# A change to a kernel

A Trainium2 kernel in raw Bass. Each change is traced through the code before it is run; then its result is given, and at the end why.

## The inputs

From the reference program:

~~~python
D_MODEL = 1024
BATCH = 1
SEQ = 256
DEPTH = 2
DEC_BATCH = 1
DEC_SEQ = 64
PAST_LEN = 512
CHUNK = 64
N_A_LAYERS = DEPTH // 2
N_B_LAYERS = DEPTH - N_A_LAYERS
N_DENSE = (DEPTH + 1) // 2
N_MOE = DEPTH // 2
GDN_HEADS = 8
GDN_DK = 128
GDN_DV = 128
GDN_QK_W = GDN_HEADS * GDN_DK
GDN_V_W = GDN_HEADS * GDN_DV
GDN_CONV_DIM = 2 * GDN_QK_W + GDN_V_W
GDN_IN_W = GDN_CONV_DIM + GDN_V_W + 2 * GDN_HEADS
CONV_W = 4
FOX_HEADS = 16
FOX_HEAD_DIM = D_MODEL // FOX_HEADS
FOX_W = FOX_HEADS * FOX_HEAD_DIM
KV_PROJ_W = 2 * FOX_W + FOX_HEADS
Q_BLOCK = 128
D_FF = 2816
N_EXPERTS = 8
TOP_K = 2
D_FF_EXPERT = 2816
NORM_EPS = 1e-6
kernel_name = "yoco_gdn_fox_stream_step"
~~~

The reference program's inputs, by name, type and shape:

~~~text
x_prompt: float32 [1, 256, 1024]
x_sample: float32 [1, 64, 1024]
c_prompt: float32 [1, 1024]
c_sample: float32 [1, 1024]
cache_k: float32 [1, 512, 16, 64]
cache_v: float32 [1, 512, 16, 64]
cache_logf: float32 [1, 512, 16]
state_delta: float32 [1, 1, 8, 128, 128]
state_conv: float32 [1, 1, 3, 3072]
ada_w: float32 [2, 1024, 6144]
ada_b: float32 [2, 6144]
pre_mix_g: float32 [2, 1024]
post_mix_g: float32 [2, 1024]
pre_ffn_g: float32 [2, 1024]
post_ffn_g: float32 [2, 1024]
gdn_w_in: float32 [1, 1024, 4112]
gdn_conv_w: float32 [1, 4, 3072]
gdn_a_log: float32 [1, 8]
gdn_dt_bias: float32 [1, 8]
gdn_o_gain: float32 [1, 128]
gdn_w_out: float32 [1, 1024, 1024]
kv_norm_g: float32 [1024]
kv_ada_w: float32 [1024, 2048]
kv_ada_b: float32 [2048]
kv_w: float32 [1024, 2064]
kv_b_f: float32 [16]
fox_w_q: float32 [1, 1024, 1024]
fox_w_o: float32 [1, 1024, 1024]
ffn_w_gate: float32 [1, 1024, 2816]
ffn_w_up: float32 [1, 1024, 2816]
ffn_w_down: float32 [1, 2816, 1024]
moe_router_w: float32 [1, 1024, 8]
moe_router_b: float32 [1, 8]
moe_w_gate: float32 [1, 8, 1024, 2816]
moe_w_up: float32 [1, 8, 1024, 2816]
moe_w_down: float32 [1, 8, 2816, 1024]
~~~

## The kernel

This version passes the check below. Parts that the changes do not touch are left out, as marked.

~~~python
import numpy as np
import concourse.bass as bass
import concourse.mybir as mybir
from concourse.alu_op_type import AluOpType as ALU
from contextlib import ExitStack
F32 = mybir.dt.float32
F32R = mybir.dt.float32r
I32 = mybir.dt.int32
U32 = mybir.dt.uint32
ACT = mybir.ActivationFunctionType
AX = mybir.AxisListType
P = 128
D = 1024
KT = D // P
TP, TS = 256, 64
T = TP + TS
STREAMS = ((0, TP), (TP, TS))
TOKEN_TILES = ((0, 128), (128, 128), (256, 64))
PAST = 512
CHUNK = 64
NCH = T // CHUNK
H, DK = 8, 128
QKV_T = 3 * H
GDN_IN = 4 * D + 2 * H
CONV = 4
FH, FD = 16, 64
# ... lines 27 to 30 left out
SLAB = 2048
RAW = 6
# ... lines 33 to 39 stand in the diff
    def __init__(self, sem):
        self.sem, self.n = sem, 0
    def on(self, eng):
        def run(ins):
            ins.then_inc(self.sem, 1)
            self.n += 1
            eng.wait_ge(self.sem, self.n)
        return run
def hbm_inputs(nc, arrays):
    return {name: nc.dram_tensor(f"in_{name}", a.shape, F32, kind="ExternalInput").ap() for name, a in arrays.items()}
def hbm_outputs(nc):
    out, order = {}, []
    shapes = {"y": (D,), "k": (FH, FD), "v": (FH, FD), "logf": (FH,)}
    for s, n in enumerate((TP, TS)):
        for name in ("y", "k", "v", "logf", "delta", "conv"):
            shape = (1, 1, H, DK, DK) if name == "delta" else (1, 1, CONV - 1, QKV_T * P) if name == "conv" else \
                (1, n) + shapes[name]
            out.setdefault(name, []).append(nc.dram_tensor(f"out_{name}{s}", shape, F32, kind="ExternalOutput").ap())
# ... lines 58 to 61 left out
UP_SLABS, DOWN_SLABS = 2 * sum(KT * n // SLAB for _, n in CHUNKS), FF // 256
EXPERT_SLABS = UP_SLABS + DOWN_SLABS
ROUND_SLABS = NE * EXPERT_SLABS
def up_slabs():
    slabs = []
    for c, (c0, n) in enumerate(CHUNKS):
# ... lines 68 to 72 left out
UP = up_slabs()
def moe_parts(i, e, j):
    if j < UP_SLABS:
        _, name, k0, kts, c0, n = UP[j]
# ... lines 77 to 80 left out
def slab_list(i):
    slabs, first = [], {}
    def cols(w, c0, n, kts=KT, k0=0):
        return w.rearrange("(k p) n -> p k n", p=P)[:, k0:k0 + kts, c0:c0 + n]
    def full(name, w, c0, c1):
# ... lines 86 to 102 stand in the diff
        slabs.append([(0, 128, KT, cols(i["ffn_w_gate"][0], f * P, P)),
                      (128, 128, KT, cols(i["ffn_w_up"][0], f * P, P))])
    first["ffn_down"] = len(slabs)
    for c in range(0, D, 256):
        for k0, nk in ((0, 8), (8, 8), (16, 6)):
            slabs.append([(0, 256, nk, cols(i["ffn_w_down"][0], c, 256, nk, k0))])
# ... lines 109 to 130 stand in the diff
        self.ident = sb("ident", [P, P])
        self.eps = sb("eps", [P, 1])
        self.ones = sb("ones", [P, P])
        self.tri_incl = sb("tri_incl", [P, P])
        self.tri_strict = sb("tri_strict", [P, P])
        self.mod = sb("mod", [P, 2 * N_ADA + 2 * KT, 2])
        self.vec_b = sb("vec_b", [P, 89])
# ... lines 138 to 142 left out
        self.ps = [ctx.enter_context(nc.psum_tensor(f"bank{b}", [P, 512], F32)) for b in range(8)]
        self.raw_full = [self.sem(f"raw_full{s}") for s in range(RAW)]
# ... lines 145 to 150 stand in the diff
        self.pool_chain = Serial(self.sem("pool_chain"))
        self.norm_sems = [self.sem(f"norm_{n}") for n in ("squared", "part", "logs", "rstd", "added", "scaled")]
        self.norm_parts = [self.sem("norm_hi"), self.sem("norm_lo")]
        self.scaled_count = self.square_count = self.stat_count = self.added_count = self.norm_part_uses = 0
        self.stores = [self.sem("stores")]
        self.n_store = [0]
        self.GAINS = {"pre_mix": 0, "post_mix": 16, "pre_ffn": 32, "post_ffn": 48, "kv": 64}
    def sb(self, name, shape, dt=F32):
# ... lines 159 to 164 stand in the diff
        if n >= len(self.slabs):
            return
        if n >= RAW:
            sp.wait_ge(self.raw_split, n - RAW + 1)
        for words, cols, kts, src in self.slabs[n]:
            width = sum(part[1] for part in self.slabs[n])
            sp.dma_start(self.slab_view(self.raw, n % RAW, words, cols, kts, width), src).then_inc(self.raw_full[n % RAW], 16)
# ... lines 172 to 175 left out
    def split_hi(self, act, n):
        words = self.used(n)
        act.wait_ge(self.raw_full[n % RAW], self.full_count(n))
        if n >= SPL:
            act.wait_ge(self.split_read, n - SPL + 1)
        act.activation(self.w_hi[:, n % SPL, 0:words], self.raw[:, n % RAW, 0:words], ACT.Copy).then_inc(self.hi_ready, 1)
    def split_lo(self, dve, n):
        words = self.used(n)
        dve.wait_ge(self.raw_full[n % RAW], self.full_count(n))
        dve.wait_ge(self.hi_ready, n + 1)
# ... lines 186 to 256 stand in the diff
        return pe.matmul(out, w_lo, x_hi, start=False, stop=stop)
    def store(self, eng, q, dst, src):
        eng.dma_start(dst, src).then_inc(self.stores[q], 16)
# ... lines 260 to 268 left out
def setup_phase(k):
    nc, i = k.nc, k.i
    with nc.sbuf_tensor("x_tok", [P, 3, D], F32) as x_tok, \
            nc.sbuf_tensor("rows_a", [112, P], F32) as rows_a, \
            nc.sbuf_tensor("rows_b", [89, P], F32) as rows_b, \
# ... lines 274 to 281 stand in the diff
        for t in range(2):
# ... lines 283 to 304 left out
        for t, (t0, nt) in enumerate(TOKEN_TILES):
            for half in range(2):
                ins = [x_tok[0:nt, t, (4 * half + q) * P:(4 * half + q + 1) * P] for q in range(4)]
                turns.append((ins, nt, k.xT[:, 4 * half:4 * half + 4, t0:t0 + nt]))
        turns.append(([rows_a[:]], 112, k.vec_a[:].unsqueeze(1)))
        turns.append(([rows_b[:]], 89, k.vec_b[:].unsqueeze(1)))
# ... lines 311 to 316 stand in the diff
        def _(pool):
            run = k.pool_chain.on(pool)
            pool.memset(k.ones[:], 1.0)
# ... lines 320 to 327 left out
            pool.affine_select(out=k.tri_strict[:], in_=k.tri_strict[:], compare_op=ALU.is_gt, fill=0.0, base=0,
                               pattern=[[1, P]], channel_multiplier=-1).then_inc(const_ready, 1)
        @block.tensor
        def _(pe):
            pe.wait_ge(const_ready, 1)
            pe.wait_ge(small_in, all_in)
            for n, (ins, width, _) in enumerate(turns):
                if n >= 8:
                    pe.wait_ge(copied, n - 7)
                for q, src in enumerate(ins):
                    last = pe.transpose(k.ps[n % 8][:, q * width:(q + 1) * width], src,
                                        k.ident[0:src.shape[0], 0:src.shape[0]])
                last.then_inc(turned, 1)
        @block.scalar
        def _(act):
# ... lines 343 to 383 stand in the diff
    with ExitStack() as mem:
        rstd = known if known is not None else mem.enter_context(nc.sbuf_tensor(f"rstd{name}", [P, T], F32))
        tmp = sq = (mem.enter_context(nc.sbuf_tensor(f"sq{name}", [P, T], F32))[:], k.y_flat[:, KT * T:KT * T + T])
        block = mem.enter_context(nc.Block())
        squared, part, logs, rstd_ready, added, scaled = k.norm_sems
# ... lines 389 to 413 left out
        def _(pe):
            if known is None:
                for kt in range(KT):
                    pe.wait_ge(squared, squares0 + kt + 1)
                    pe.matmul(k.ps[7][:, 0:T], k.ones[:], sq[kt % 2], start=(kt == 0),
                              stop=(kt == KT - 1)).then_inc(part, 1)
# ... lines 420 to 445 left out
def plain_norm_phase(k, src, gain, scale, shift, h32, name, rstd):
    nc = k.nc
    with nc.sbuf_tensor(f"tmp{name}", [P, 4, T], F32) as tmp, nc.semaphore(f"scaled{name}") as scaled, \
# ... lines 449 to 462 left out
        def _(act):
            for kt in range(KT):
                act.wait_ge(scaled, kt + 1)
                for s, (c0, n) in enumerate(STREAMS):
                    last = act.activation(h32[:, kt, c0:c0 + n], tmp[:, kt % 4, c0:c0 + n], ACT.Identity,
                                          bias=shift[:, kt, s:s + 1])
                last.then_inc(moved, 1)
# ... lines 470 to 474 left out
        squared, part, logs, rstd_ready, added, scaled = k.norm_sems
# ... lines 476 to 498 left out
        def _(pe):
            for j in range(n_squares):
                pe.wait_ge(squared, squares0 + j + 1)
                pe.matmul(k.ps[7 - j // KT][:, 0:T], k.ones[:], sq[:, j % 2, :], start=(j % KT == 0),
                          stop=(j % KT == KT - 1)).then_inc(part, 1)
# ... lines 504 to 524 left out
        w_hi = k.slab_view(k.w_hi, m % SPL, 0, 256, n_k[g], 256)
        w_lo = k.slab_view(k.w_lo, m % SPL, 0, 256, n_k[g], 256)
        for half in range(2):
# ... lines 528 to 537 left out
    nc, n0, n_slabs = k.nc, k.first["w_in"], 16
# ... lines 539 to 544 left out
        def _(sp):
            for n in range(n0, n0 + n_slabs):
                k.load(sp, n + RAW)
        @block.tensor
        def _(pe):
            def bank_free(tile):
                if tile - 6 >= QKV_T:
                    pe.wait_ge(z_ready, tile - 5 - QKV_T)
                elif tile >= 6:
                    pe.wait_ge(xp_ready, tile - 5)
            dense_tiles(k, pe, n0, n_slabs, [KT], h_hi, h_lo, k.ps[0:6], bank_free)
# ... lines 556 to 622 left out
        def _(pe):
            for c in range(NCH):
                for kt in range(KT):
                    last = pe.matmul(psum[:, c, :], h32[:, kt, c * CHUNK:(c + 1) * CHUNK], k.wba[:, kt, :],
                                     start=(kt == 0), stop=(kt == KT - 1))
            last.then_inc(ba_done, 1)
# ... lines 629 to 671 left out
        def _(pe):
            for j in range(pieces):
                pe.wait_ge(squared, j + 1)
                if j >= 4:
                    pe.wait_ge(logs, j - 3)
                pe.matmul(k.ps[j % 4][:], k.ones[:], sq[:, j % 2, :], start=True, stop=True).then_inc(summed, 1)
        @block.vector
        def _(dve):
            for j in range(pieces):
                dve.wait_ge(root, j + 1)
                x = flat[:, j * 512:(j + 1) * 512]
                dve.scalar_tensor_tensor(x, x, DK ** -0.5 if j < pieces // 2 else 1.0, inv[:, j, :], ALU.mult, ALU.mult)
# ... lines 684 to 699 left out
def delta_order():
    pe, dve, act = [], [], []
    state = [("ks", "rhs", None), ("vnew", None, "vnew"), ("out", None, "out"), ("state", "state", None)]
    def add(c, n):
# ... lines 704 to 720 left out
def delta_phase(k, qkv, beta, g, oT):
    nc, i, o = k.nc, k.i, k.o
# ... lines 723 to 729 stand in the diff
        def sem(name):
            return mem.enter_context(nc.semaphore(name))
# ... lines 732 to 748 left out
        block = mem.enter_context(nc.Block())
# ... lines 750 to 754 left out
        def wide(bank):
            return bank[0:CHUNK].rearrange("p (h n) -> p h n", h=4)
        def pair(lo_bank, hi_bank, h):
            return (lo_bank, hi_bank)[h // 4][0:CHUNK, (h % 4) * DK:(h % 4 + 1) * DK]
        def chunk(c):
            cols = slice(c * CHUNK, (c + 1) * CHUNK)
# ... lines 761 to 763 left out
            return q, key, v, y, vb, kt, qkv[0:CHUNK, 2 * H:3 * H, cols]
# ... lines 765 to 773 stand in the diff
        @block.tensor
        def _(pe):
# ... lines 776 to 803 left out
            for c in range(NCH):
# ... lines 805 to 808 left out
                    pe.wait_ge(dve_step, at(DVE, c - 2, "state"))
# ... lines 810 to 816 stand in the diff
                for h in range(H):
# ... lines 818 to 833 left out
                for n in levels:
                    pe.wait_ge(lb_step, len(LEVELS) * c + n + 1)
                    for half, hs in halves:
# ... lines 837 to 839 left out
                            last = pe.matmul(heads(b[3 + h // 4])[:, h, :], lbs[n % 2][:, h, :], x[:, h, :], start=True, stop=True)
# ... lines 841 to 847 stand in the diff
                        for h in range(hs.start, hs.stop):
                            pe.matmul(bank[:, h % 4, :], y[:, h, :], pm[:, h, :], start=True, stop=True)
                        for h in range(hs.start, hs.stop):
                            last = pe.matmul(bank[:, 4 + h % 4, :], pm[:, h, :], y[:, h, :], start=True, stop=True)
# ... lines 852 to 858 stand in the diff
            run = k.dve_chain.on(dve)
# ... lines 860 to 862 left out
            ident = k.ident[0:CHUNK, 0:CHUNK].unsqueeze(1).to_broadcast([CHUNK, H, CHUNK])
# ... lines 864 to 884 left out
            for c in range(NCH):
# ... lines 886 to 889 left out
                dve.tensor_tensor(bg[:], ident, over(beta[:, c, :]), ALU.mult).then_inc(dve_step, 1)
# ... lines 891 to 893 left out
                run(dve.tensor_tensor(et[:], heads(b[1]), over(gc[:, c, :]), ALU.subtract))
                dve.tensor_tensor(tail[:], heads(b[1])[:, :, CHUNK - 1], gc[:, c, :], ALU.subtract)
# ... lines 896 to 902 stand in the diff
                run(dve.tensor_tensor(lt[:], heads(b[3]), et[:], ALU.mult))
# ... lines 904 to 907 left out
                dve.tensor_tensor(y, ident, y, ALU.subtract).then_inc(dve_step, 1)
# ... lines 909 to 919 left out
                for n in levels:
                    for j, (half, hs) in enumerate(halves):
                        dve.wait_ge(pe_step, at(PE, c, f"xy{n}{half}"))
                        dve.wait_ge(dve_step, at(DVE, c, f"xy{n - 1}{half}" if n else "y0"))
                        dve.tensor_tensor(x[:, hs, :], x[:, hs, :], heads(b[5 + j])[:, 0:4, :], ALU.subtract)
                        dve.tensor_tensor(y[:, hs, :], y[:, hs, :], heads(b[5 + j])[:, 4:8, :],
# ... lines 926 to 949 stand in the diff
                _, _, _, _, vb, _, _ = chunk(c)
# ... lines 951 to 955 left out
                elif n == 2:
                    act.wait_ge(pe_step, at(PE, c, "out"))
                    act.activation(oT[:, :, c * CHUNK:(c + 1) * CHUNK], heads(b[7], P), ACT.Copy).then_inc(act_step, 1)
            for c in range(NCH):
                act.wait_ge(pe_step, at(PE, c, "rows"))
# ... lines 961 to 967 stand in the diff
                act.wait_ge(pe_step, at(PE, c, "turn_y"))
                act.wait_ge(dve_step, at(DVE, c, "decayed"))
                act.activation(x, heads(b[3]), ACT.Copy).then_inc(act_step, 1)
                for n in levels:
                    for j, (half, hs) in enumerate(halves):
                        act.wait_ge(pe_step, at(PE, c, f"p{n}{half}"))
# ... lines 974 to 983 stand in the diff
    with nc.sbuf_tensor("row_out", [6, QKV_T * P], F32) as row_out, nc.semaphore("rows_turned") as turned, \
            nc.semaphore("rows_out") as copied, nc.Block() as block:
        @block.tensor
        def _(pe):
            for q in range(QKV_T // 4):
                for j in range(4):
                    last = pe.transpose(k.ps[1 + q][0:6, j * P:(j + 1) * P], last_rows[:, 4 * q + j, :], k.ident[:])
                last.then_inc(turned, 1)
        @block.vector
        def _(dve):
            for q in range(QKV_T // 4):
                dve.wait_ge(turned, q + 1)
                dve.tensor_copy(row_out[:, q * 512:(q + 1) * 512], k.ps[1 + q][0:6, :]).then_inc(copied, 1)
        @block.sync
        def _(sp):
            sp.wait_ge(copied, QKV_T // 4)
            for s in range(2):
                k.store(sp, 0, o["conv"][s][0, 0], row_out[3 * s:3 * s + 3, :])
            sp.wait_ge(k.stores[0], k.n_store[0])
def gated_norm_phase(k, oT, z_silu, hi, lo):
# ... lines 1004 to 1007 left out
    with nc.sbuf_tensor("o_sq", [P, 2, 512], F32) as sq, nc.sbuf_tensor("o_inv", [P, pieces, 512], F32) as inv, \
            nc.semaphore("o_squared") as squared, nc.semaphore("o_summed") as summed, \
            nc.semaphore("o_inverse") as inverse, nc.semaphore("o_root") as root, nc.semaphore("o_scaled") as scaled, \
            nc.semaphore("o_hi") as hi_done, nc.semaphore("o_lo") as lo_done, nc.Block() as block:
# ... lines 1012 to 1027 left out
        def _(pe):
            for j in range(pieces):
                pe.wait_ge(squared, j + 1)
                pe.matmul(k.ps[1 + j][:], k.ones[:], sq[:, j % 2, :], start=True, stop=True).then_inc(summed, 1)
# ... lines 1032 to 1046 left out
def copy_phase(k, n0, n_slabs, n_k, x_hi, x_lo, dst, name, scale=1.0):
    nc = k.nc
    groups = n_slabs // len(n_k)
    with nc.semaphore(f"emptied_{name}") as emptied, nc.Block() as block:
        @block.sync
        def _(sp):
            for n in range(n0, n0 + n_slabs):
                k.load(sp, n + RAW)
        @block.tensor
        def _(pe):
            def bank_free(tile):
                if tile >= 6:
                    pe.wait_ge(emptied, tile - 5)
            dense_tiles(k, pe, n0, n_slabs, n_k, x_hi, x_lo, k.ps[0:6], bank_free)
# ... lines 1061 to 1073 left out
        def _(dve):
            k.ahead_lo(dve, n0 + n_slabs - 1 + AHEAD)
# ... lines 1076 to 1079 left out
        def _(act):
            for kt in range(KT):
                act.activation(hi[:, kt, :], src[:, kt, :], ACT.Copy).then_inc(hi_done, 1)
        @block.vector
        def _(dve):
            for kt in range(KT):
                dve.wait_ge(hi_done, kt + 1)
                dve.tensor_tensor(lo[:, kt, :], src[:, kt, :], hi[:, kt, :], ALU.subtract)
def ffn_up_phase(k, h_hi, h_lo, a_hi, a_lo):
    nc, n0, n_slabs = k.nc, k.first["ffn_up"], FT
# ... lines 1090 to 1094 left out
        def _(sp):
            for n in range(n0, n0 + n_slabs):
                k.load(sp, n + RAW)
        @block.tensor
        def _(pe):
            def bank_free(tile):
                if tile >= 6:
                    pe.wait_ge(a_ready, (tile - 6) // 2 + 1)
            dense_tiles(k, pe, n0, n_slabs, [KT], h_hi, h_lo, k.ps[0:6], bank_free)
# ... lines 1104 to 1143 left out
    nc, n0, n_slabs = k.nc, k.first["kv_w2"], 4
    with nc.semaphore("v_emptied") as emptied, nc.Block() as block:
        @block.sync
        def _(sp):
            for n in range(n0, n0 + n_slabs):
                k.load(sp, n + RAW)
# ... lines 1150 to 1178 left out
        def _(dve):
            k.ahead_lo(dve, n0 + n_slabs - 1 + AHEAD)
# ... lines 1181 to 1186 left out
        ps = k.ps[6][:, 0:3 * FH].rearrange("p (t h) -> p t h", h=FH)
# ... lines 1188 to 1234 left out
        def _(act):
            run = k.act_chain.on(act)
            act.wait_ge(pre, 1)
            run(act.activation(lt[:], logf[:], ACT.Abs))
            run(act.activation(lt[:], lt[:], ACT.Exp, scale=-1.0))
            act.activation(lt[:], lt[:], ACT.Ln, bias=1.0).then_inc(ln_ready, 1)
        @block.sync
        def _(sp):
            sp.wait_ge(ready, 1)
            k.store(sp, 0, k.o["logf"][0][0].rearrange("(t p) h -> p t h", p=P), logf[:, 0:2, :])
            k.store(sp, 0, k.o["logf"][1][0], logf[0:TS, 2, :])
def key_phase(k, k_new, v_new, past_k, k_past_t, k_rows_p, k_rows_s, caches_in):
# ... lines 1247 to 1249 left out
        for half in range(2):
# ... lines 1251 to 1253 left out
        for half in range(2):
            turns.append(([(past_k[:, t, (4 * half + q) * P:(4 * half + q + 1) * P], P) for q in range(4)], P, P,
                          k_past_t[:, 4 * half:4 * half + 4, t * P:(t + 1) * P]))
    with nc.semaphore("k_turned") as turned, nc.semaphore("k_copied") as copied, nc.Block() as block:
# ... lines 1258 to 1275 left out
        def _(sp):
            sp.wait_ge(copied, 6)
            for name, prompt, sample in (("k", k_rows_p, k_rows_s[:]), ("v", v_new[:, 0:2, :], v_new[0:TS, 2, :])):
                k.store(sp, 0, o[name][0][0].rearrange("(t p) h d -> p t (h d)", p=P), prompt)
                k.store(sp, 0, o[name][1][0].rearrange("p h d -> p (h d)"), sample)
            sp.wait_ge(k.stores[0], k.n_store[0])
SCORES = 2 * P + P + TS + PAST
# ... lines 1283 to 1289 stand in the diff
        def sem(name):
            return mem.enter_context(nc.semaphore(name))
# ... lines 1292 to 1294 left out
        scored, shifted, exped, normed = sem("scored"), sem("shifted"), sem("exped"), sem("normed")
        turned, turned_copied, mixed, out_copied = sem("p_turned"), sem("p_copied"), sem("mixed"), sem("out_copied")
        cleared = sem("cleared")
# ... lines 1298 to 1308 stand in the diff
                rows = slice(FD * (h % 2), FD * (h % 2) + FD)
# ... lines 1310 to 1347 left out
            pe.wait_ge(cleared, 1)
# ... lines 1349 to 1360 stand in the diff
            dve.memset(total[:], 1.0)
            run(dve.memset(sc[:], 0.0))
            dve.memset(neg_max[:], 0.0).then_inc(cleared, 1)
            dve.wait_ge(cleared, 1)
# ... lines 1365 to 1386 left out
            shift(0)
# ... lines 1388 to 1397 stand in the diff
                act.wait_ge(shifted, h + 1)
                for j, (rows, c0, c1) in enumerate(softmaxes):
                    s = sc[0:rows, h % 2, c0:c1]
# ... lines 1401 to 1403 left out
            def copy_out(h):
                act.wait_ge(mixed, h + 1)
                act.activation(qT[:, h // 2, :], b[7][:, 0:T], ACT.Copy).then_inc(out_copied, 1)
# ... lines 1407 to 1413 stand in the diff
                if h >= 2:
                    act.wait_ge(mixed, h - 1)
                p = pt[:, h % 2, :]
                act.activation(p[:, 0:3 * P], b[5][:, 0:3 * P], ACT.Copy)
                act.activation(p[0:TS, C_NEW:C_PAST], b[5][0:TS, 3 * P:3 * P + TS], ACT.Copy)
                act.activation(p[:, C_PAST:C_PAST + 4 * TS], b[6][:, 0:4 * TS], ACT.Copy).then_inc(turned_copied, 1)
# ... lines 1420 to 1426 stand in the diff
        def _(pool):
            run = k.pool_chain.on(pool)
            run(pool.memset(mask[:], 0.0))
            pool.affine_select(out=mask[:, P:2 * P], in_=mask[:, P:2 * P], compare_op=ALU.is_ge, fill=MASKED, base=0,
                               pattern=[[-1, P]], channel_multiplier=1)
# ... lines 1432 to 1435 left out
def router_phase(k, h32, h_hi, h_lo, slot, gate2, rounds):
    nc = k.nc
    with ExitStack() as mem:
        def sb(name, shape, dt=F32):
            return mem.enter_context(nc.sbuf_tensor(name, shape, dt))
        def sem(name):
            return mem.enter_context(nc.semaphore(name))
# ... lines 1443 to 1450 left out
        block = mem.enter_context(nc.Block())
# ... lines 1452 to 1455 left out
        def _(pool):
            pool.iota(iota8[:], pattern=[[1, NE]], base=0, channel_multiplier=0, allow_small_or_imprecise_dtypes=True)
            pool.iota(k.iota[:], pattern=[[1, P]], base=0, channel_multiplier=0,
                      allow_small_or_imprecise_dtypes=True).then_inc(iota_ready, 1)
# ... lines 1460 to 1561 left out
    n0 = k.first["moe"]
    def sb(name, shape, dt=F32):
        return mem.enter_context(nc.sbuf_tensor(name, shape, dt))
# ... lines 1565 to 1572 left out
        def sem(name):
            return sems.enter_context(nc.semaphore(name))
# ... lines 1575 to 1579 left out
        block = sems.enter_context(nc.Block())
# ... lines 1581 to 1589 left out
        def each_round(eng, run_round, first=0):
# ... lines 1591 to 1601 left out
        def _(pool):
            pool.memset(k.y_flat[:], 0.0).then_inc(added, 1)
# ... lines 1604 to 1865 left out
def final_phase(k):
    nc = k.nc
    with nc.sbuf_tensor("y_sums", [P, 4], F32) as sums, nc.semaphore("y_cleared") as cleared, nc.semaphore("y_squared") as squared, \
            nc.semaphore("y_logs") as logs, nc.semaphore("y_root") as root, nc.semaphore("y_scaled") as scaled, \
            nc.semaphore("y_done") as done, nc.Block() as block:
# ... lines 1871 to 1882 left out
        def _(dve):
# ... lines 1884 to 1891 left out
            for t, (t0, nt) in enumerate(TOKEN_TILES):
                dve.scalar_tensor_tensor(rows[0:nt, t, :], rows[0:nt, t, :], sums[0:nt, t:t + 1], k.x_tok[0:nt, t, :], ALU.mult,
                                         ALU.add).then_inc(done, 1)
        @block.sync
        def _(sp):
            for t, (t0, nt) in enumerate(TOKEN_TILES):
                sp.wait_ge(done, t + 1)
                k.store(sp, 0, k.o["y"][t // 2][0, t * P % TP:t * P % TP + nt, :], rows[0:nt, t, :])
            sp.wait_ge(k.stores[0], k.n_store[0])
def build(nc, i, o):
    ctx = ExitStack()
# ... lines 1903 to 1917 stand in the diff
            return tuple(stack.enter_context(nc.sbuf_tensor(f"{name}_{part}", [P, tiles, T], F32R)) for part in ("hi", "lo"))
        with ExitStack() as gdn:
            def sb(name, shape, dt=F32):
                return gdn.enter_context(nc.sbuf_tensor(name, shape, dt))
            z_silu = sb("z_silu", [P, H, T])
            with nc.sbuf_tensor("qkv", [P, QKV_T, T], F32) as qkv, \
                    nc.sbuf_tensor("last_rows", [P, QKV_T, 6], F32) as last_rows, \
                    nc.sbuf_tensor("beta", [CHUNK, NCH, H], F32) as beta, nc.sbuf_tensor("g", [CHUNK, NCH, H], F32) as g:
                with ExitStack() as s:
                    h32 = k.yT
# ... lines 1928 to 1942 stand in the diff
            a_hi, a_lo = parts(s, "ffn_act", FT)
            with ExitStack() as s2:
                h_hi, h_lo = parts(s2, "h_ffn0")
# ... lines 1946 to 1949 left out
        with ExitStack() as s:
            def sb(name, shape, dt=F32):
                return s.enter_context(nc.sbuf_tensor(name, shape, dt))
# ... lines 1953 to 1956 left out
            caches_in = s.enter_context(nc.semaphore("caches_in"))
            with nc.Block() as block:
                @block.scalar
                def _(act):
                    act.dma_start(v_past[:], i["cache_v"][0].rearrange("(t p) h d -> p t (h d)", p=P)).then_inc(caches_in, 16)
                    act.dma_start(past_logf[:], i["cache_logf"][0].rearrange("(t p) h -> p t h", p=P)).then_inc(caches_in, 16)
            causal_mask(k, mask)
            kv_scale, kv_shift = k.mod[:, KV_MOD + KT:KV_MOD + 2 * KT, :], k.mod[:, KV_MOD:KV_MOD + KT, :]
            with ExitStack() as s2:
                h_hi, h_lo = parts(s2, "h_kv")
# ... lines 1967 to 1969 left out
                    def _(pe):
                        pe.wait_ge(caches_in, 32)
# ... lines 1972 to 1976 left out
            with nc.sbuf_tensor("past_k", [P, PAST // P, D], F32) as past_k:
                with nc.Block() as block:
                    @block.scalar
                    def _(act):
                        act.dma_start(past_k[:], i["cache_k"][0].rearrange("(t p) h d -> p t (h d)", p=P)).then_inc(caches_in, 16)
                key_phase(k, k_new, v_new, past_k, k_past, k_rows_p, k_rows_s, caches_in)
            with ExitStack() as s2:
                h_hi, h_lo = parts(s2, "h_mix1")
# ... lines 1985 to 1991 stand in the diff
            copy_phase(k, k.first["w_o"], 4, [KT], o_hi, o_lo, k.yT, "w_o")
        residual_phase(k, k.mod_tiles(1, GT_M), k.gain("post_mix", 1), "_m1", rstd_x)
        with ExitStack() as s:
            def sb(name, shape, dt=F32):
                return s.enter_context(nc.sbuf_tensor(name, shape, dt))
            k.iota = k.tri_incl
            k.ident_r = sb("ident_r", [P, P], F32R)
            h_hi, h_lo = sb("h_tok_hi", [P, 3, D], F32R), sb("h_tok_lo", [P, 3, D], F32R)
# ... lines 2000 to 2005 left out
def kernel(**inputs):
# ... lines 2007 to 2011 left out
    got = run_bass_kernel_spmd(nc, [{f"in_{name}": a for name, a in arrays.items()}], core_ids=[0]).results[0]
    order = [("y", 0), ("y", 1)] + [(name, s) for s in range(2) for name in ("k", "v", "logf", "delta", "conv")]
    return tuple(got[f"out_{name}{s}"] for name, s in order)
~~~

## The check

Each version is built for the chip and then run in the instruction-level simulator with its race detector on. The run must end, and the outputs must be finite and agree with the reference within bounds. A version can fail by a data race, a semaphore race, a deadlock, NaN or inf, wrong values, a read of memory that it has not written, or a refusal by the build. The simulator fills memory that was never written with NaN and refuses most reads of bytes that still belong to an earlier tile.

## Change 1, to the kernel above

~~~diff
--- before.py
+++ after.py
@@ -33,7 +33,7 @@
 SPL = 3
 AHEAD = 2
 MASKED = -1e30
-C_AT = 12
+C_AT = 6
 N_ADA = 6 * KT
 ADA_GROUP = 8
 class Serial:
@@ -86,17 +86,7 @@
         first.setdefault(name, len(slabs))
         for c in range(c0, c1, 256):
             slabs.append([(0, 256, KT, cols(w, c, 256))])
-    def wide(name, w, c0, c1):
-        first.setdefault(name, len(slabs))
-        for c in range(c0, c1, 512):
-            for k0 in (0, KT // 2):
-                slabs.append([(0, 512, KT // 2, cols(w, c, 512, KT // 2, k0))])
-    ada = i["ada_w"]
-    wide("ada_0", ada[0], 0, 2 * D)
     full("w_in", i["gdn_w_in"][0], 0, 4 * D)
-    wide("ada_1", ada[0], 2 * D, 6 * D)
-    wide("ada_1", i["kv_ada_w"], 0, 2 * D)
-    wide("ada_1", ada[1], 0, 2 * D)
     full("w_out", i["gdn_w_out"][0], 0, D)
     first["ffn_up"] = len(slabs)
     for f in range(FT):
@@ -109,22 +99,27 @@
     full("kv_w", i["kv_w"], 0, D)
     full("kv_w2", i["kv_w"], D, 2 * D)
     full("w_q", i["fox_w_q"][0], 0, D)
-    wide("ada_5", ada[1], 2 * D, 6 * D)
     full("w_o", i["fox_w_o"][0], 0, D)
     first["moe"] = len(slabs)
     for e in range(NE):
         for j in range(EXPERT_SLABS):
             slabs.append(moe_parts(i, e, j))
     return slabs, first
+def ada_slabs(i):
+    def wide(w, c0, c1):
+        w = w.rearrange("(k p) n -> p k n", p=P)
+        return [w[:, k0:k0 + KT // 2, c:c + 512] for c in range(c0, c1, 512) for k0 in (0, KT // 2)]
+    ada = i["ada_w"]
+    return wide(ada[0], 0, 6 * D) + wide(i["kv_ada_w"], 0, 2 * D) + wide(ada[1], 0, 6 * D)
 class Kernel:
     def __init__(self, nc, ctx, i, o):
         self.nc, self.ctx, self.i, self.o = nc, ctx, i, o
         self.slabs, self.first = slab_list(i)
         self.next_hi = self.next_lo = 0
+        self.split_limit = self.first["w_out"]
+        self.ada_src = ada_slabs(i)
         sb = self.sb
         self.raw = sb("raw", [P, RAW, SLAB])
-        self.w_hi = sb("w_hi", [P, SPL, SLAB], F32R)
-        self.w_lo = sb("w_lo", [P, SPL, SLAB], F32R)
         self.x_flat, self.y_flat = sb("xT", [P, 3 * D]), sb("yT", [P, 3 * D])
         self.xT, self.yT = (t[:, 0:KT * T].rearrange("p (k n) -> p k n", k=KT) for t in (self.x_flat, self.y_flat))
         self.x_tok, self.y_tok = (t[:].rearrange("p (t n) -> p t n", t=3) for t in (self.x_flat, self.y_flat))
@@ -145,6 +140,8 @@
         self.raw_split = self.sem("raw_split")
         self.hi_ready = self.sem("hi_ready")
         self.split_read = self.sem("split_read")
+        self.ada_full = [self.sem(f"ada_full{s}") for s in range(2 * SPL)]
+        self.ada_read = self.sem("ada_read")
         self.ada_copied, self.ada_turned, self.ada_kept = self.sem("ada_copied"), self.sem("ada_turned"), self.sem("ada_kept")
         self.dve_chain = Serial(self.sem("dve_chain"))
         self.act_chain = Serial(self.sem("act_chain"))
@@ -159,6 +156,12 @@
         return self.ctx.enter_context(self.nc.sbuf_tensor(name, shape, dt))
     def sem(self, name):
         return self.ctx.enter_context(self.nc.semaphore(name))
+    def split_buffers(self, stack, name):
+        self.w_hi, self.w_lo = (stack.enter_context(self.nc.sbuf_tensor(f"{part}_{name}", [P, SPL, SLAB], F32R, side="right"))
+                                for part in ("w_hi", "w_lo"))
+    def ada_buffers(self, stack, name):
+        ring = stack.enter_context(self.nc.sbuf_tensor(f"ada_{name}", [P, 2 * SPL, SLAB], F32, side="right"))
+        self.ada_ring = [ring[:, s, :].rearrange("p (k n) -> p k n", n=512) for s in range(2 * SPL)]
     def slab_view(self, t, slot, words, cols, kts, width):
         return t[:, slot, 0:kts * width].rearrange("p (k n) -> p k n", k=kts)[:, :, words:words + cols]
     def load(self, sp, n):
@@ -186,71 +189,61 @@
         dve.tensor_tensor(self.w_lo[:, n % SPL, 0:words], self.raw[:, n % RAW, 0:words],
                           self.w_hi[:, n % SPL, 0:words], ALU.subtract).then_inc(self.raw_split, 1)
     def ahead_hi(self, act, upto):
-        while self.next_hi <= upto and self.next_hi < self.first["moe"]:
+        while self.next_hi <= upto and self.next_hi < self.split_limit:
             self.split_hi(act, self.next_hi)
             self.next_hi += 1
     def ahead_lo(self, dve, upto):
-        while self.next_lo <= upto and self.next_lo < self.first["moe"]:
+        while self.next_lo <= upto and self.next_lo < self.split_limit:
             self.split_lo(dve, self.next_lo)
             self.next_lo += 1
-    def ada_units(self, n0, groups):
-        self.ada_n0, self.ada_first = n0, groups[0]
+    def ada_load(self, sp, n):
+        if n >= 2 * SPL:
+            sp.wait_ge(self.ada_read, n - 2 * SPL + 1)
+        sp.dma_start(self.ada_ring[n % (2 * SPL)], self.ada_src[n]).then_inc(self.ada_full[n % (2 * SPL)], 16)
+    def ada_units(self, groups):
+        self.ada_first = groups[0]
         self.ada_total = len(groups) * (ADA_GROUP + 1)
-        self.ada_done = {"pe": 0, "act": 0, "dve": 0, "pool": 0}
+        self.ada_done = {"pe": 0, "act": 0, "dve": 0}
     def ada_unit(self, eng):
         g, j = divmod(self.ada_done[eng], ADA_GROUP + 1)
         self.ada_done[eng] += 1
-        return self.ada_first + g, j, self.ada_n0 + g * ADA_GROUP + j
+        g += self.ada_first
+        return g, j, g * ADA_GROUP + j
     def ada_pe(self, pe, count=1):
         for _ in range(min(count, self.ada_total - self.ada_done["pe"])):
             g, j, n = self.ada_unit("pe")
             if j < ADA_GROUP:
-                pe.wait_ge(self.raw_split, n + 1)
+                pe.wait_ge(self.ada_full[n % (2 * SPL)], 16 * (n // (2 * SPL) + 1))
                 if j == 0 and g:
                     pe.wait_ge(self.ada_kept, g)
                 block, half = divmod(j, 2)
                 for q in range(KT // 2):
-                    kt = half * (KT // 2) + q
-                    for w in (self.w_hi, self.w_lo):
-                        last = pe.matmul(self.ps[0][0:16, :], self.c_parts[:, kt, C_AT - 4 * block:C_AT - 4 * block + 16],
-                                         self.slab_view(w, n % SPL, 0, 512, KT // 2, 512)[:, q, :],
-                                         start=(j == 0 and q == 0 and w is self.w_hi),
-                                         stop=(j == ADA_GROUP - 1 and kt == KT - 1 and w is self.w_lo))
-                last.then_inc(self.split_read, 1)
+                    last = pe.matmul(self.ps[0][32 * q:32 * q + 32, :],
+                                     self.c_pad[:, half * (KT // 2) + q, C_AT - 2 * block:C_AT - 2 * block + 32],
+                                     self.ada_ring[n % (2 * SPL)][:, q, :], start=(j == 0), stop=(j == ADA_GROUP - 1))
+                last.then_inc(self.ada_read, 1)
             else:
                 pe.wait_ge(self.ada_copied, g + 1)
                 for q in range(4):
-                    last = pe.transpose(self.ps[0][:, 16 * q:16 * q + 16], self.ada_rows[:, q * P:(q + 1) * P],
-                                        self.ident[0:16, 0:16])
+                    last = pe.matmul(self.ps[0][:, 8 * q:8 * q + 8], self.ada_rows[:, q * P:(q + 1) * P], self.ada_sum[:],
+                                     start=True, stop=True)
                 last.then_inc(self.ada_turned, 1)
     def ada_act(self, act, count=1):
         for _ in range(min(count, self.ada_total - self.ada_done["act"])):
             g, j, n = self.ada_unit("act")
-            if j < ADA_GROUP:
-                self.ahead_hi(act, n + AHEAD)
-            else:
-                act.wait_ge(self.split_read, n)
-                act.activation(self.ada_rows[:], self.ps[0][0:16, :], ACT.Copy).then_inc(self.ada_copied, 1)
-    def ada_pool(self, pool, count=1):
-        for _ in range(min(count, self.ada_total - self.ada_done["pool"])):
-            g, j, n = self.ada_unit("pool")
-            if j < ADA_GROUP:
-                self.ahead_lo(pool, n + AHEAD)
-    def ada_dve(self, dve, count=1, low=True):
+            if j == ADA_GROUP:
+                act.wait_ge(self.ada_read, n)
+                act.activation(self.ada_rows[:], self.ps[0][:], ACT.Copy).then_inc(self.ada_copied, 1)
+    def ada_dve(self, dve, count=1):
         for _ in range(min(count, self.ada_total - self.ada_done["dve"])):
             g, j, n = self.ada_unit("dve")
-            if j < ADA_GROUP:
-                if low:
-                    self.ahead_lo(dve, n + AHEAD)
-            else:
+            if j == ADA_GROUP:
                 dve.wait_ge(self.ada_turned, g + 1)
                 tiles = slice(16 * g, 16 * g + 16)
                 mod = self.mod[:, tiles, :].rearrange("p (j q) s -> p q j s", q=4)
                 bias = self.vec_a[:, tiles].rearrange("p (j q) -> p q j", q=4).unsqueeze(3).to_broadcast([P, 4, 4, 2])
-                got = self.ps[0][:, 0:64].rearrange("p (q j r) -> p q j r", q=4, j=4)
-                run = self.dve_chain.on(dve)
-                run(dve.tensor_tensor(mod, got[:, :, :, 0:2], bias, ALU.add))
-                dve.tensor_tensor(mod, mod, got[:, :, :, 2:4], ALU.add).then_inc(self.ada_kept, 1)
+                got = self.ps[0][:, 0:32].rearrange("p (q j s) -> p q j s", q=4, j=4)
+                dve.tensor_tensor(mod, got, bias, ALU.add).then_inc(self.ada_kept, 1)
     def three(self, pe, out, w_hi, w_lo, x_hi, x_lo, start, stop):
         pe.matmul(out, w_hi, x_hi, start=start, stop=False)
         pe.matmul(out, w_hi, x_lo, start=False, stop=False)
@@ -274,8 +267,7 @@
             nc.sbuf_tensor("conv_rows", [7, QKV_T * P], F32) as conv_rows, \
             nc.semaphore("small_in") as small_in, nc.semaphore("const_ready") as const_ready, \
             nc.semaphore("turned") as turned, nc.semaphore("copied") as copied, \
-            nc.semaphore("silu_ready") as silu_ready, nc.semaphore("c_cleared") as cleared, \
-            nc.semaphore("c_high") as c_high, nc.Block() as block:
+            nc.semaphore("c_cleared") as cleared, nc.Block() as block:
         loads = []
         def rows(dst, src):
             loads.append((dst, src))
@@ -311,6 +303,8 @@
         turns.append(([conv_rows[:, q * P:(q + 1) * P] for q in range(QKV_T)], 7, k.conv_cols[:]))
         @block.sync
         def _(sp):
+            for n in range(2 * SPL):
+                k.ada_load(sp, n)
             for n in range(RAW):
                 k.load(sp, n)
         @block.gpsimd
@@ -343,41 +337,33 @@
             for dst, src in loads:
                 act.dma_start(dst, src).then_inc(small_in, 16)
             act.wait_ge(copied, len(turns))
+            act.wait_ge(cleared, 1)
             for s, c in ((0, 73), (1, 81)):
-                last = act.activation(k.silu_c[:, :, s], k.vec_b[:, c:c + KT], ACT.Silu)
-            last.then_inc(silu_ready, 1)
-            act.wait_ge(silu_ready, 1)
-            act.wait_ge(cleared, 1)
-            act.activation(k.c_parts[:, :, C_AT:C_AT + 2], k.silu_c[:], ACT.Copy).then_inc(c_high, 1)
-        @block.vector
-        def _(dve):
+                act.activation(k.c_pad[:, :, C_AT + s], k.vec_b[:, c:c + KT], ACT.Silu)
+        @block.vector
+        def _(dve):
+            dve.memset(k.c_pad[:], 0.0).then_inc(cleared, 1)
+            dve.wait_ge(const_ready, 1)
+            dve.tensor_reduce(k.ada_sum[:], k.ident[:].rearrange("p (j c) -> p c j", c=32)[:, 0:8, :], AX.X, ALU.add)
             for n, (ins, width, dst) in enumerate(turns):
                 dve.wait_ge(turned, n + 1)
                 src = k.ps[n % 8][:, 0:len(ins) * width].rearrange("p (q n) -> p q n", n=width)
                 dve.tensor_copy(dst, src).then_inc(copied, 1)
-            dve.tensor_scalar(k.c_parts[:].rearrange("p k n -> p (k n)"), k.ones[:, 0:1].to_broadcast([P, KT * (16 + C_AT)]), 0.0,
-                              None, ALU.mult).then_inc(cleared, 1)
-            dve.wait_ge(c_high, 1)
-            dve.tensor_tensor(k.c_parts[:, :, C_AT + 2:C_AT + 4], k.silu_c[:], k.c_parts[:, :, C_AT:C_AT + 2],
-                              ALU.subtract)
 def ada_phase(k):
-    n0 = k.first["ada_0"]
-    k.ada_units(n0, [0])
+    k.ada_units([0])
     with k.nc.Block() as block:
         @block.sync
         def _(sp):
-            for n in range(n0, n0 + ADA_GROUP):
-                k.load(sp, n + RAW)
+            for n in range(2 * SPL, ADA_GROUP):
+                k.ada_load(sp, n)
         @block.tensor
         def _(pe):
             k.ada_pe(pe, ADA_GROUP + 1)
         @block.scalar
         def _(act):
-            k.ahead_hi(act, n0 + AHEAD - 1)
             k.ada_act(act, ADA_GROUP + 1)
         @block.vector
         def _(dve):
-            k.ahead_lo(dve, n0 + AHEAD - 1)
             k.ada_dve(dve, ADA_GROUP + 1)
 def norm_phase(k, src, gain, scale, shift, hi, lo, h32=None, name="", known=None):
     nc = k.nc
@@ -723,7 +709,7 @@
     PE, DVE, AC = delta_order()
     def at(steps, c, name):
         return steps.index((c, name)) + 1
-    k.ada_units(k.first["ada_1"], range(1, 5))
+    k.ada_units(range(1, 7))
     with ExitStack() as mem:
         def sb(name, shape):
             return mem.enter_context(nc.sbuf_tensor(name, shape, F32))
@@ -765,9 +751,8 @@
         @block.sync
         def _(sp):
             sp.dma_start(state[1][:], i["state_delta"][0, 0].rearrange("h a e -> a h e")).then_inc(state_in, 16)
-            n0 = k.first["ada_1"]
-            for n in range(n0, n0 + 4 * ADA_GROUP):
-                k.load(sp, n + RAW)
+            for n in range(ADA_GROUP, 7 * ADA_GROUP):
+                k.ada_load(sp, n)
             for s, c in ((0, NCH - 2), (1, NCH - 1)):
                 sp.wait_ge(dve_step, at(DVE, c, "state"))
                 k.store(sp, 0, o["delta"][s][0, 0].rearrange("h a e -> a h e"), state[s][:])
@@ -810,7 +795,7 @@
                 pe.matmul(b[1][:], k.ones[0:CHUNK, :], ug[:].rearrange("p h n -> p (h n)"), start=True, stop=True)
                 pe.matmul(b[2][:], k.ones[0:CHUNK, :], bg[:].rearrange("p h n -> p (h n)"), start=True,
                           stop=True).then_inc(pe_step, 1)
-                k.ada_pe(pe)
+                k.ada_pe(pe, 2)
                 pe.wait_ge(dve_step, at(DVE, c, "kb"))
                 for h in range(H):
                     pe.matmul(heads(b[3])[:, h, :], key[:, h, :], kb[:, h, :], start=True, stop=True)
@@ -841,7 +826,7 @@
                         last.then_inc(pe_step, 1)
                     if c >= 1 and n < 4:
                         state_step(c - 1, n)
-                    k.ada_pe(pe)
+                    k.ada_pe(pe, 2)
                     for half, hs in halves:
                         pe.wait_ge(act_step, at(AC, c, f"p{n}{half}"))
                         bank = heads(b[5 + hs.start // 4])
@@ -852,7 +837,7 @@
                         last.then_inc(pe_step, 1)
             for n in range(4):
                 state_step(NCH - 1, n)
-                k.ada_pe(pe)
+                k.ada_pe(pe, 2)
             k.ada_pe(pe, 99)
         @block.vector
         def _(dve):
@@ -896,7 +881,7 @@
                 dve.tensor_copy(g_last[:, c % 2, :], eg[:, :, CHUNK - 1])
                 dve.tensor_scalar(et[:], et[:], 0.0, None, ALU.min).then_inc(dve_step, 1)
                 dve.tensor_tensor(kb[:], key, heads(b[2], P), ALU.mult).then_inc(dve_step, 1)
-                k.ada_dve(dve, 1, low=False)
+                k.ada_dve(dve, 2)
                 dve.wait_ge(act_step, at(AC, c, "et"))
                 run(dve.tensor_tensor(et[:], et[:], tri, ALU.mult))
                 dve.wait_ge(pe_step, at(PE, c, "gram"))
@@ -926,24 +911,20 @@
                                           ALU.subtract).then_inc(dve_step, 1)
                     if c >= 1 and n < 4:
                         state_step(c - 1, n)
-                    k.ada_dve(dve, 1, low=False)
+                    k.ada_dve(dve, 2)
             for n in range(4):
                 state_step(NCH - 1, n)
-                k.ada_dve(dve, 1, low=False)
-            k.ada_dve(dve, 99, low=False)
+                k.ada_dve(dve, 2)
+            k.ada_dve(dve, 99)
         @block.gpsimd
         def _(pool):
             for c in range(NCH):
-                k.ada_pool(pool)
                 pool.wait_ge(dve_step, at(DVE, c, "lower"))
                 for n in levels:
                     if n >= 2:
                         pool.wait_ge(pe_step, at(PE, c, f"p{n - 2}b"))
-                        k.ada_pool(pool)
                     pool.tensor_tensor(lbs[n % 2][:], lt[:], level_mask[:, n + 1, :].unsqueeze(1).to_broadcast([CHUNK, H, CHUNK]),
                                        ALU.mult).then_inc(lb_step, 1)
-                k.ada_pool(pool, 2)
-            k.ada_pool(pool, 99)
         @block.scalar
         def _(act):
             def state_step(c, n):
@@ -961,7 +942,7 @@
                 if c:
                     act.wait_ge(dve_step, at(DVE, c - 1, "decayed"))
                 act.activation(eg[:], heads(b[1], P), ACT.Exp).then_inc(act_step, 1)
-                k.ada_act(act)
+                k.ada_act(act, 2)
                 act.wait_ge(dve_step, at(DVE, c, "diff"))
                 act.activation(tail[:], tail[:], ACT.Exp)
                 act.activation(et[:], et[:], ACT.Exp).then_inc(act_step, 1)
@@ -974,10 +955,10 @@
                         act.activation(pm[:, hs, :], heads(b[3 + j])[:, hs, :], ACT.Copy).then_inc(act_step, 1)
                     if c >= 1 and n < 4:
                         state_step(c - 1, n)
-                    k.ada_act(act)
+                    k.ada_act(act, 2)
             for n in range(4):
                 state_step(NCH - 1, n)
-                k.ada_act(act)
+                k.ada_act(act, 2)
             k.ada_act(act, 99)
 def conv_rows_phase(k, last_rows):
     nc, o = k.nc, k.o
@@ -1283,7 +1264,6 @@
 C_Q0, C_Q1, C_NEW, C_PAST = 0, P, 3 * P, 3 * P + TS
 def attention_phase(k, qT, k_new, k_past, v_new, v_past, f_cols, neg_rows, mask):
     nc = k.nc
-    k.ada_units(k.first["ada_5"], (5, 6))
     with ExitStack() as mem:
         def sb(name, shape):
             return mem.enter_context(nc.sbuf_tensor(name, shape, F32))
@@ -1298,11 +1278,6 @@
         block = mem.enter_context(nc.Block())
         b = k.ps
         softmaxes = ((P, C_Q0, C_Q1), (P, C_Q1, C_NEW), (TS, C_NEW, SCORES))
-        @block.sync
-        def _(sp):
-            n0 = k.first["ada_5"]
-            for n in range(n0, n0 + 2 * ADA_GROUP):
-                k.load(sp, n + RAW)
         @block.tensor
         def _(pe):
             def score(h):
@@ -1349,12 +1324,10 @@
             score(0)
             score(1)
             for h in range(FH):
-                k.ada_pe(pe)
                 turn(h)
                 if h + 2 < FH:
                     score(h + 2)
                 mix(h)
-            k.ada_pe(pe, 99)
         @block.vector
         def _(dve):
             run = k.dve_chain.on(dve)
@@ -1388,10 +1361,8 @@
             shift(1)
             for h in range(FH):
                 norm(h)
-                k.ada_dve(dve)
                 if h + 2 < FH:
                     shift(h + 2)
-            k.ada_dve(dve, 99)
         @block.scalar
         def _(act):
             def exps(h):
@@ -1407,7 +1378,6 @@
             exps(0)
             exps(1)
             for h in range(FH):
-                k.ada_act(act)
                 if h >= 2 and h % 2 == 0:
                     copy_out(h - 1)
                 act.wait_ge(turned, h + 1)
@@ -1420,7 +1390,6 @@
                 if h + 2 < FH:
                     exps(h + 2)
             copy_out(FH - 1)
-            k.ada_act(act, 99)
 def causal_mask(k, mask):
     with k.nc.Block() as block:
         @block.gpsimd
@@ -1903,15 +1872,17 @@
     with ctx:
         k = Kernel(nc, ctx, i, o)
         ada_mem = ctx.enter_context(ExitStack())
-        k.c_parts = ada_mem.enter_context(nc.sbuf_tensor("c_parts", [P, KT, 16 + C_AT], F32R))
-        k.ada_rows = ada_mem.enter_context(nc.sbuf_tensor("ada_rows_t", [16, 512], F32))
+        k.c_pad = ada_mem.enter_context(nc.sbuf_tensor("c_pad", [P, KT, 32 + C_AT], F32))
+        k.ada_rows = ada_mem.enter_context(nc.sbuf_tensor("ada_rows", [P, 512], F32))
+        k.ada_sum = ada_mem.enter_context(nc.sbuf_tensor("ada_sum", [P, 8], F32))
         k.vec_a = ada_mem.enter_context(nc.sbuf_tensor("vec_a", [P, 112], F32))
         early = ctx.enter_context(ExitStack())
-        k.silu_c = early.enter_context(nc.sbuf_tensor("silu_c", [P, KT, 2], F32))
         k.wba = early.enter_context(nc.sbuf_tensor("wba", [P, KT, 2 * H], F32))
         k.a_log = early.enter_context(nc.sbuf_tensor("a_log", [CHUNK, H], F32))
         k.dt_bias = early.enter_context(nc.sbuf_tensor("dt_bias", [CHUNK, H], F32))
         k.conv_cols = early.enter_context(nc.sbuf_tensor("conv_cols", [P, QKV_T, 7], F32))
+        right = ctx.enter_context(ExitStack())
+        k.ada_buffers(right, "start")
         setup_phase(k)
         ada_phase(k)
         def parts(stack, name, tiles=KT):
@@ -1928,15 +1899,23 @@
                     h_hi, h_lo = parts(s, "h_mix0")
                     norm_phase(k, k.xT, k.gain("pre_mix", 0), k.mod_tiles(0, SC_M), k.mod_tiles(0, SH_M), h_hi, h_lo,
                                h32, "_m0")
-                    conv_phase(k, h_hi, h_lo, qkv, z_silu, last_rows)
+                    right.close()
+                    with ExitStack() as split:
+                        k.split_buffers(split, "in")
+                        conv_phase(k, h_hi, h_lo, qkv, z_silu, last_rows)
                     gates_phase(k, h32, beta, g)
                 unit_phase(k, qkv)
-                delta_phase(k, qkv, beta, g, k.yT)
+                with ExitStack() as ring:
+                    k.ada_buffers(ring, "delta")
+                    delta_phase(k, qkv, beta, g, k.yT)
+                k.split_buffers(ctx, "main")
+                k.split_limit = k.first["moe"]
                 conv_rows_phase(k, last_rows)
             o_hi, o_lo = parts(gdn, "o")
             gated_norm_phase(k, k.yT, z_silu, o_hi, o_lo)
             copy_phase(k, k.first["w_out"], 4, [KT], o_hi, o_lo, k.yT, "w_out")
         early.close()
+        ada_mem.close()
         rstd_x = k.x_flat[:, KT * T:KT * T + T]
         residual_phase(k, k.mod_tiles(0, GT_M), k.gain("post_mix", 0), "_m0", rstd_x)
         with ExitStack() as s:
@@ -1985,7 +1964,6 @@
                 norm_phase(k, k.xT, k.gain("pre_mix", 1), k.mod_tiles(1, SC_M), k.mod_tiles(1, SH_M), h_hi, h_lo, None, "_m1", rstd_x)
                 copy_phase(k, k.first["w_q"], 4, [KT], h_hi, h_lo, k.yT, "w_q", scale=FD ** -0.5)
             attention_phase(k, k.yT, k_new, k_past, v_new, v_past, f_cols, neg_rows, mask)
-        ada_mem.close()
         with ExitStack() as s:
             o_hi, o_lo = parts(s, "attn_o")
             split_phase(k, k.yT, o_hi, o_lo, "attn_o")
~~~

### Trace

1. The diff, hunk by hunk.
   - Constants: `C_AT` goes from 12 to 6.
   - `slab_list` loses the ada slabs, so `first["w_in"]` becomes 0 and `first["w_out"]` 16. A new `ada_slabs` lists them separately.
   - `Kernel.__init__`: adds `split_limit`, six `ada_full` semaphores and `ada_read`. `w_hi`/`w_lo` move to `split_buffers`; `ada_buffers` makes a six-slot fp32 ring.
   - `ada_pe` uses one fp32 matmul per q into four quadrants of bank 0, then matmuls by `ada_sum`. `ada_act` and `ada_dve` shrink; `ada_pool` goes.
   - Setup: ring loads, `c_pad`, `ada_sum`. `ada_phase` runs group 0 only.
   - Delta: groups 1 to 6, two units per slot on PE, ACT and DVE; Pool units removed.
   - Attention: all ada work removed.
   - `build`: scopes for the ring and split buffers; `ada_mem.close()` moves earlier.

2. Slab counts. `wide(ada[0], 0, 6*D)` gives 12 blocks × 2 = 24, the kv part 8, the last 24: 56 = 7 × 8. Groups 0 to 6 cover 7 × 16 = 112 tiles, which equals `2 * N_ADA + 2 * KT` = 96 + 16. The counts agree.

3. Do the padded operands land right? `c_pad` is 38 wide with silu at 6 and 7. Block 0 takes 6:38, so silu is at columns 0 and 1; block 3 takes 0:32, so silu is at 6 and 7. Output row is 32q + 2·block + s. `start=(j == 0)` is the first write in each quadrant; the Trainium skill's PSUM page says groups in different quadrants of one bank are independent, so one q's start does not clear another's bits. Outputs start at 0, 32, 64 and 96, which are legal column tiles. All 128 rows are written, so `self.ps[0][:]` reads nothing stale.

4. `ada_sum`: `"p (j c) -> p c j", c=32` cut to `0:8` and reduced gives 1 where p % 32 == c, shape [P, 8]. The fold yields [128, 8] per q, 32 columns in all, and `p (q j s)` matches 4·4·2. Bias has the same shape. The values are right.

5. First writers. `c_pad` is cleared by the DVE memset, then `act.wait_ge(cleared, 1)` precedes the Silu writes, and `copied` covers `vec_b`. `ada_sum` reads `ident` after `dve.wait_ge(const_ready, 1)`. PE reads both only in the next Block, the same kind of boundary that carried the old last DVE write of `c_parts`. Every new name has a writer before its reader.

6. Ring trips. Setup loads n = 0..5 with no wait. n = 6 waits `ada_read` ≥ 1, n = 7 waits 2. PE at n = 7 waits `ada_full[1]` ≥ 32, and slot 1 has had n = 1 and 7. In delta, n = 8 needs `ada_full[2]` ≥ 32 (n = 2, 8); n = 55 needs `ada_full[1]` ≥ 160, and slot 1 gets n = 1, 7, …, 55, ten loads. One slot's semaphore never has two DMAs in flight, because the `ada_read` wait lies between them.

7. Split queue. `split_limit` = 16 stops conv at slab 15, before the buffers close. Loads run to slab 21 with `raw_split` ≥ 16, reachable. In delta nothing splits. `copy_phase` resumes with `ahead_lo(dve, n0 + n_slabs - 1 + AHEAD)`, whose `while` starts at 16. Its ACT lines are left out, so their order is not judged.

8. Delta units: can PE block on something that lies behind itself? Units on each engine are numbered u = 0, 1, …, with j = u % 9, group 1 + u // 9. Two per slot means slot s holds u = 2s and 2s + 1. Slot 0 of chunk 0 holds u = 0, 1. Level n of chunk 0 is slot n + 1, so n = 0, 1, 2 hold u = 2..7, all slab units of group 1. Level n = 3 is slot 4 and holds u = 8 (j = 8 of group 1) and u = 9 (j = 0 of group 2). The number of levels is in left-out lines, but `if c >= 1 and n < 4: state_step(c - 1, n)` runs all four state steps only if there are at least four, so n = 3 exists.

9. PE at slot 4, u = 8: `pe.wait_ge(self.ada_copied, g + 1)` with g = 1 needs 2. ACT reaches its slot 4 after its `p3` copies; PE signalled both `p3` halves just before `ada_pe`. ACT then waits `ada_read` ≥ 16, met by PE's u = 7 in slot 3, and copies. This wait is met, and PE issues the fold and raises `ada_turned` to 2.

10. PE, same call, u = 9: j = 0 and g = 2, so `if j == 0 and g: pe.wait_ge(self.ada_kept, g)` needs `ada_kept` ≥ 2. Group 0 gave 1. The second increment comes from DVE's u = 8, in DVE's own slot 4, the `k.ada_dve(dve, 2)` at the end of level n = 3.

11. Where is DVE then? Its level loop begins `dve.wait_ge(pe_step, at(PE, c, f"xy{n}{half}"))`, does the subtractions for both halves, and only then calls `ada_dve`. So its slot 4 lies behind `xy3a` and `xy3b`. On PE, those come from the `for half, hs in halves` loop printed after `k.ada_pe(pe, 2)`. PE waits on `ada_kept` before issuing them; DVE waits on them before raising `ada_kept`. Each waits on the other for ever.

12. Does any line let DVE be ahead? Its earlier calls are one after `kb` and those of levels 0, 1 and 2: four calls, units 0 to 7. Unit 8 is not reachable sooner in the printed calls. Chunk slot 0 would be safe, since there DVE's call precedes `et` and `gram`, but the crossing falls at slot 4, a level slot. With one unit per slot, the turn was at slot 8 and the next j = 0 at slot 9, a slot later than DVE's keep. The doubled count is what joins them.

13. Remaining places. Attention loses whole load, split and unit streams, and slab order stays linear there: `w_q` loads six ahead into `w_o`. Space: `c_pad` grows 896 → 1216 bytes per partition, `ada_sum` adds 32, `silu_c` frees 64; the ring and the split pair are each 49152 bytes and are not held together. `vec_a` is used by ada work only, so the earlier `ada_mem.close()` is after its last printed read.

14. Weighing. The arithmetic, ring counts and buffer lifetimes hold. The cycle of steps 10 and 11 is fixed by program order, not by timing, and is met in chunk 0 of the delta phase, before any output. The forecast is a deadlock between the tensor and vector engines at level 3 of the first chunk. What remains uncertain is a build refusal over the new allocations or some left-out call.

Verdict before the run: it deadlocks (chance of passing: 4 in 100).

### Result

The version deadlocked.

~~~text
DeadlockException: Deadlock detected!
simulate(): machine quiescent with 54 timeline(s) still parked — deadlock:
  core 0 I-2247: parked on SemWait { wait: SyncWait { sync_type: semaphore, id: 115, ant_name: Some("ada_read"), wait_mode: sem_ge_imm, wait_value: Some(17), wait_reg: None }, receive_overhead_ns: 0 }
  core 0 I-2513: parked on SemWait { wait: SyncWait { sync_type: semaphore, id: 118, ant_name: Some("ada_kept"), wait_mode: sem_ge_imm, wait_value: Some(2), wait_reg: None }, receive_overhead_ns: 29 }
  core 0 I-3838: parked on SemWait { wait: SyncWait { sync_type: semaphore, id: 150, ant_name: Some("pe_step"), wait_mode: sem_ge_imm, wait_value: Some(20), wait_reg: None }, receive_overhead_ns: 11 }
[cut]
~~~

## Trying a fix

Steps 10 and 11 found it: `ada_kept` at 2 is PE's wait, `pe_step` at 20 likely DVE's `xy3a`, and `ada_read` at 17 is SP loading n = 22. A tenth, empty unit per group keeps a fold and the next j = 0 out of one call on all three engines.

~~~diff
--- before.py
+++ after.py
@@ -203,8 +203,8 @@
     def ada_units(self, groups):
         self.ada_first = groups[0]
-        self.ada_total = len(groups) * (ADA_GROUP + 1)
+        self.ada_total = len(groups) * (ADA_GROUP + 2)
         self.ada_done = {"pe": 0, "act": 0, "dve": 0}
     def ada_unit(self, eng):
-        g, j = divmod(self.ada_done[eng], ADA_GROUP + 1)
+        g, j = divmod(self.ada_done[eng], ADA_GROUP + 2)
         self.ada_done[eng] += 1
         g += self.ada_first
@@ -223,5 +223,5 @@
                                      self.ada_ring[n % (2 * SPL)][:, q, :], start=(j == 0), stop=(j == ADA_GROUP - 1))
                 last.then_inc(self.ada_read, 1)
-            else:
+            elif j == ADA_GROUP:
                 pe.wait_ge(self.ada_copied, g + 1)
                 for q in range(4):
~~~

Ten units make five slots of two: the fold shares its slot only with the empty unit, so PE meets the next `ada_kept` wait one slot later, after issuing the `xy` products DVE needs. `ada_phase` still runs nine units, and the 99 calls finish any of the sixty left over. No memory is added. The remaining risk is a fault after the delta phase, such as the resumed split queue, which the deadlock hid. Chance of passing: 85 in 100.

The patched version passed the check.

The pass confirms that an empty tenth unit breaks the cycle and that the resumed split queue holds in the simulator; the patched version was not run on a chip. It cures the fault and keeps the two-unit calls, giving up one unit place in ten per group. The cure depends on the count: a fold and the next j = 0 now stand two units apart, so a call of two cannot hold both wherever it starts, but a call of three or four units could join them again. Naming DVE's `xy3a` rested on left-out lines.

## Why change 1 failed

The deciding rule is in the code: each engine runs its instructions in program order, so a wait inside a call holds back everything that the call precedes. Before the change, one unit per slot protected these lines: the fold and the next j = 0 lay in different calls, with the `xy` products issued between them. A chip would hang too: the Trainium skill's page on debugging hangs names unsatisfiable semaphore waits as a cause.

The trace in hindsight. The forecast was right, and steps 10 to 12 decided it.

Recounted, these hold: 56 slabs in 7 groups; `ada_full[1]` at 160 for n = 55; `c_pad` at 8 × 38 × 4 = 1216 bytes; the ring and the split pair at 49152 bytes each.

Step 8's fourth level was inferred from `n < 4`, since LEVELS is left out; the printed `ada_kept` 2 and `ada_read` 17 fit that reading. Step 13's last read of `vec_a` rested on printed lines only. The build doubt of step 14 is settled, because the failing version reached the simulator, and the patched version keeps the same allocations.

To carry over. When a change raises how many units of interleaved side work each engine runs per slot, find the call where one group's last unit and the next group's first fall together, and check that the wait between them does not need an engine that is itself waiting for work issued after that call.
